# A change to a kernel

A Trainium2 kernel in Tile. Each change is traced through the code before it is run; then its result is given, and at the end why.

## The inputs

From the reference program:

~~~python
D_MODEL = 1024
BATCH = 1
SEQ = 256
DEPTH = 2
HEAD_DIM = 64
SWA_HEADS = 8
SWA_KV_HEADS = 2
SWA_WINDOW = 128
SWA_BLOCK = SWA_WINDOW
RWKV_HEADS = 8
RWKV_DIM = RWKV_HEADS * HEAD_DIM
RWKV_W_LORA = 64
RWKV_A_LORA = 64
RWKV_G_LORA = 128
RWKV_GN_EPS = 64e-5
NSA_HEADS = 16
NSA_KV_HEADS = 4
CMP_LEN = 32
CMP_STRIDE = 16
CMP_HIDDEN = 256
SEL_LEN = 64
N_SEL = 8
NSA_WINDOW = 256
NSA_QBLOCK = 64
N_BRANCH = 3
D_FF = 2816
CONV_WIDTH = 3
NORM_EPS = 1e-6
N_EVEN = (DEPTH + 1) // 2
N_ODD = DEPTH // 2
SWA_Q_COLS = SWA_HEADS * HEAD_DIM
SWA_KV_COLS = SWA_KV_HEADS * HEAD_DIM
SWA_COLS = SWA_Q_COLS + 2 * SWA_KV_COLS
RWKV_SPLITS = (RWKV_DIM, RWKV_DIM, RWKV_DIM, RWKV_W_LORA, RWKV_A_LORA, RWKV_G_LORA)
RWKV_COLS = sum(RWKV_SPLITS)
HY_COLS = SWA_COLS + RWKV_COLS
HY_OUT = SWA_Q_COLS + RWKV_DIM
NSA_KV_COLS = NSA_KV_HEADS * HEAD_DIM
NSA_SPLITS = (NSA_HEADS * HEAD_DIM,) + (NSA_KV_COLS,) * 6 + (NSA_HEADS * N_BRANCH,)
NSA_COLS = sum(NSA_SPLITS)
N_MIXERS = 2
def setup_inputs(seed=0):
    out = dict(first_inputs(seed))
    for name, value in second_inputs(seed + 1).items():
        if name != "x":
            out[name + "_2"] = value
    return out
def setup_inputs(seed=0):
    import zlib
    import numpy as np
    out = dict(_drawn_inputs(seed))
    spreads = {}
    factors = {'swa_sinks': 2.867,
     'rwkv_ln_b': 5.994,
     'nsa_cmp_pos_k': 8.0,
     'ffn_conv_b': 6.701,
     'b_mod_2': 2.996,
     'ssd_conv_b_2': 8.0,
     'ssd_d_2': 8.0,
     'ssd_norm_g_2': 4.263,
     'mla_q_norm_g_2': 8.0,
     'mla_kv_norm_g_2': 8.0,
     'mla_w_uq_2': 2.71,
     'mla_q_head_g_2': 8.0,
     'mla_k_head_g_2': 8.0}
    for name, (base, spread) in spreads.items():
        noise = np.random.default_rng([zlib.crc32(name.encode()), seed]).standard_normal(out[name].shape)
        drawn = base * np.exp(spread * noise) if base else spread * noise
        out[name] = jnp.asarray(drawn.astype(out[name].dtype))
    for name, factor in factors.items():
        out[name] = (out[name] * factor).astype(out[name].dtype)
    return out
~~~

## The kernel

This version passes the check below. Parts that the changes do not touch are left out, as marked.

~~~python
import math
from contextlib import ExitStack
import numpy as np
import concourse.bass as bass
import concourse.tile as tile
from concourse import mybir
F32 = mybir.dt.float32
F32R = mybir.dt.float32r
I32 = mybir.dt.int32
AF = mybir.ActivationFunctionType
ALU = mybir.AluOpType
AX = mybir.AxisListType
PSUM = bass.MemoryType.PSUM
D_MODEL = 1024
T = 256
NC8 = 8
D_FF = 2816
EPS = 1e-6
NEG = -1.0e30
NRAW, NHL, K4, RW = 3, 2, 13, 10
class CB:
    def __init__(self):
        self.parts, self.off, self.n = [], {}, 0
    def add(self, name, a):
        a = np.asarray(a, np.float32).reshape(128, -1)
        self.off[name] = (self.n, a.shape[1])
        self.parts.append(a)
        self.n += a.shape[1]
# ... lines 29 to 71 left out
class Net:
    def __init__(self, ctx, tc, ins):
        self.tc = tc
        self.nc = tc.nc
        self.ins = ins
        self.cp = ctx.enter_context(tc.tile_pool(name="const", bufs=1))
        self.wp = ctx.enter_context(tc.tile_pool(name="weights", bufs=1))
        self.ap = ctx.enter_context(tc.tile_pool(name="acts", bufs=1))
        self.pp = ctx.enter_context(tc.tile_pool(name="psum", bufs=1, space=PSUM))
        self.dp = ctx.enter_context(tc.tile_pool(name="scratch", bufs=1, space=bass.MemoryType.DRAM))
        self.n = 0
        self.cols = {}
        self.consts()
    def uid(self, s):
        self.n += 1
        return f"{s}_{self.n}"
    def mm_ps(self):
        return self.pp.tile([128, 512], F32, name=self.uid("mm"), tag="mm", bufs=4)
    def acc_ps(self):
        return self.pp.tile([128, 512], F32, name=self.uid("ac"), tag="acc", bufs=4)
    def t(self, shape, name, dt=F32):
        n = int(np.prod(shape[1:]))
        tag, bufs = next((f"t{m}", b) for m, b in ((16, 24), (64, 12), (128, 8), (256, 12), (257, 2)) if n <= m)
        if n > 128 and n <= 256:
            tag = "k1"
        return self.ap.tile(list(shape), dt, name=self.uid(name), tag=tag, bufs=bufs)
    def k1(self, shape=(128, 256), dt=F32):
        return self.ap.tile(list(shape), dt, name=self.uid("k1"), tag="k1", bufs=12)
    def k2(self, shape=(128, 512)):
        return self.ap.tile(list(shape), F32, name=self.uid("k2"), tag="k2", bufs=5)
    def k4(self, shape=(128, 1024), dt=F32):
        return self.ap.tile(list(shape), dt, name=self.uid("k4"), tag="k4", bufs=K4)
    def rw(self, shape=(128, 1024)):
        return self.ap.tile(list(shape), F32, name=self.uid("rw"), tag="rw", bufs=RW)
    def consts(self):
        nc = self.nc
        cb = make_consts()
        self.cb = cb
        ct = self.cp.tile([128, cb.n], F32, name="constt")
        nc.sync.dma_start(ct, self.ins["const"])
        self.const = lambda n: ct[:, cb.off[n][0]:cb.off[n][0] + cb.off[n][1]]
        self.ident = self.const("ident")
        self.ones = self.cp.tile([128, 128], F32, name="ones")
        nc.vector.memset(self.ones, 1.0)
        self.mhalf = self.cp.tile([128, 64], F32, name="mhalf")
        nc.gpsimd.memset(self.mhalf, -0.5)
        self.hsel = []
        for h in range(2):
            s = self.cp.tile([128, 128], F32, name=f"hsel{h}")
            nc.vector.memset(s, 0.0)
            hs = slice(h * 64, h * 64 + 64)
            nc.vector.tensor_copy(s[hs, h * 64:h * 64 + 64], self.const("istk")[hs])
            self.hsel.append(s)
        self.sinks = self.cp.tile([128, 8], F32, name="sinks")
        if "swa_sinks" in self.ins:
            nc.sync.dma_start(self.sinks, self.ins["swa_sinks"].to_broadcast([128, 8]))
    def load_cols(self, items):
# ... lines 129 to 143 left out
        for name, ap, n in items:
            self.cols[name] = self.cp.tile([128, n], F32, name="col_" + name)
# ... lines 146 to 153 left out
    def weights(self, parts, n, shape, eng=None):
        nc = self.nc
        raw = self.wp.tile([128, n], F32, name=self.uid("raw"), tag="raw", bufs=NRAW)
        rv = shape(raw)
        for view, ap in parts:
            nc.sync.dma_start(view(rv), ap)
        hi = self.wp.tile([128, n], F32R, name=self.uid("hi"), tag="hi", bufs=NHL)
        lo = self.wp.tile([128, n], F32R, name=self.uid("lo"), tag="lo", bufs=NHL)
# ... lines 162 to 166 left out
        return shape(hi), shape(lo)
    def wchunk(self, W, k0, nk, c0, nc_):
        ap = W[k0 * 128:(k0 + nk) * 128, c0:c0 + nc_].rearrange("(k p) c -> p k c", p=128)
        return self.weights([(lambda v: v, ap)], nk * nc_, lambda x: x.rearrange("p (k c) -> p k c", k=nk))
    def mm3(self, out, wh, wl, ah, al, start, stop, **kw):
        nc = self.nc
        nc.tensor.matmul(out, wh, ah, start=start, stop=False, **kw)
        nc.tensor.matmul(out, wh, al, start=False, stop=False, **kw)
        nc.tensor.matmul(out, wl, ah, start=False, stop=stop, **kw)
    def split(self, src, hi, lo, eng="pool"):
        nc = self.nc
        nc.scalar.copy(hi, src)
        (nc.gpsimd if eng == "pool" else nc.vector).tensor_sub(lo, src, hi.bitcast(F32))
    def hl(self, n):
        m = max(1, n // 4)
        per = n // m
        if per == 2:
            a = self.k4([128, 2, 2, 256], F32R)
            return [a[:, 0, j] for j in range(2)], [a[:, 1, j] for j in range(2)]
        out = []
        for _ in range(2):
            ts_ = [self.k4([128, per, 256], F32R) for _ in range(m)]
            out.append([ts_[j // per][:, j % per] for j in range(n)])
        return out
    def rstd_bc(self, srcs, D=1024, eps=EPS):
        nc = self.nc
        acc = self.k1()
        for i, s in enumerate(srcs):
            if i == 0:
                nc.scalar.activation(acc, s, AF.Square)
            else:
                sq = self.k1()
                nc.scalar.activation(sq, s, AF.Square)
                nc.vector.tensor_add(acc, acc, sq)
        ps = self.mm_ps()
        for tt in range(2):
            nc.tensor.matmul(ps[:, tt * 128:(tt + 1) * 128], acc[:, tt * 128:(tt + 1) * 128], self.ones,
                             start=True, stop=True)
        v = self.t([128, 2], "rs2")
        nc.vector.tensor_scalar(v, ps[:, 0:256:128], 1.0 / D, eps, op0=ALU.mult, op1=ALU.add)
        r = self.t([128, 2], "rs2b")
        nc.gpsimd.tensor_tensor(r, v, self.mhalf[:, :2], op=ALU.pow)
        bc = self.mm_ps()
        for tt in range(2):
            nc.tensor.matmul(bc[:, tt * 128:(tt + 1) * 128], r[:, tt:tt + 1].to_broadcast([128, 128]), self.ident,
                             start=True, stop=True)
        rb = self.k1()
        nc.scalar.copy(rb, bc[:, :256])
        return rb
    def prenorm(self, x, g, tag="h"):
        nc = self.nc
        rb = self.rstd_bc([x[:, c, :] for c in range(8)])
        hh, hl = self.hl(8)
        for c in range(8):
            h = self.k1()
            nc.vector.scalar_tensor_tensor(h, x[:, c, :], g[:, c:c + 1], rb, op0=ALU.mult, op1=ALU.mult)
            self.split(h, hh[c], hl[c], "pool" if c % 2 else "dve")
        return hh, hl
    def postnorm_add(self, x, srcs, g):
        nc = self.nc
        rb = self.rstd_bc(srcs)
        for c in range(8):
            m = self.k1()
            nc.vector.scalar_tensor_tensor(m, srcs[c], g[:, c:c + 1], rb, op0=ALU.mult, op1=ALU.mult)
            (nc.gpsimd if c % 2 else nc.vector).tensor_add(x[:, c, :], x[:, c, :], m)
    def ffn(self, hh, hl, Wa, Wb, Wd, elem):
        nc = self.nc
        acc = [self.acc_ps() for _ in range(4)]
        nfc = D_FF // 128
        ng = nfc // 2
        ups = {}
        def up(g):
            ga = self.wchunk(Wa, 0, 8, g * 256, 256)
            gb = self.wchunk(Wb, 0, 8, g * 256, 256)
            ah, al = self.hl(2)
            for j in range(2):
                ps = []
                for (wh, wl) in (ga, gb):
                    p = self.mm_ps()
                    for k in range(8):
                        c = slice(j * 128, (j + 1) * 128)
                        self.mm3(p[:, :256], wh[:, k, c], wl[:, k, c], hh[k], hl[k], k == 0, k == 7)
                    ps.append(p)
                o = self.k1()
                elem(2 * g + j, ps[0][:, :256], ps[1][:, :256], o)
                self.split(o, ah[j], al[j], "pool")
            ups[g] = (ah, al)
        def down(g, last=False):
            wh, wl = self.wchunk(Wd, g * 2, 2, 0, 1024)
            ah, al = ups.pop(g)
            order = [(j, m) for m in range(8) for j in range(2)] if last else [(j, m) for j in range(2) for m in range(8)]
            for j, m in order:
                c = slice(m * 128, (m + 1) * 128)
                first = g == 0 and j == 0
                self.mm3(acc[m // 2][:, (m % 2) * 256:(m % 2) * 256 + 256], wh[:, j, c], wl[:, j, c],
                         ah[j], al[j], first and m % 2 == 0, g == ng - 1 and j == 1,
                         skip_group_check=True)
        for g in range(ng):
            up(g)
            if g:
                down(g - 1)
        down(ng - 1, True)
        return [acc[m // 2][:, (m % 2) * 256:(m % 2) * 256 + 256] for m in range(8)]
    def conv_ffn(self, x, layer):
        nc, ins = self.nc, self.ins
        cw = [self.cols[f"convw{layer}{i}"] for i in range(3)]
        cb = self.cols[f"convb{layer}"]
        hh, hl = self.prenorm(x, self.cols["ffn_pre"][:, layer * 8:layer * 8 + 8])
        W = ins["ffn_w_up"][layer]
        def elem(j, pa, pb, o):
            c = self.k1()
            nc.scalar.activation(c, pa, AF.Identity, bias=cb[:, j:j + 1], scale=cw[2][:, j:j + 1])
            nc.vector.scalar_tensor_tensor(c[:, 2:], pa[:, :254], cw[0][:, j:j + 1], c[:, 2:], op0=ALU.mult, op1=ALU.add)
            nc.vector.scalar_tensor_tensor(c[:, 1:], pa[:, :255], cw[1][:, j:j + 1], c[:, 1:], op0=ALU.mult, op1=ALU.add)
            gl = self.k1()
            nc.scalar.activation(gl, c, AF.Gelu_apprx_tanh)
            nc.vector.tensor_mul(o, gl, pb)
        m = self.ffn(hh, hl, W[:, :D_FF], W[:, D_FF:], ins["ffn_w_down"][layer], elem)
        self.postnorm_add(x, m, self.cols["ffn_post"][:, layer * 8:layer * 8 + 8])
    def load_x(self, src):
        nc = self.nc
        x = self.ap.tile([128, 8, 256], F32, name="xres", tag="xres", bufs=1)
        for tt in range(2):
            st = self.k4()
            nc.sync.dma_start(st, src[tt * 128:(tt + 1) * 128, :])
            for q in range(2):
                ps = self.mm_ps()
                for c in range(4):
                    nc.tensor.transpose(ps[:, c * 128:(c + 1) * 128], st[:, (q * 4 + c) * 128:(q * 4 + c + 1) * 128], self.ident)
                nc.scalar.copy(x[:, q * 4:q * 4 + 4, tt * 128:(tt + 1) * 128], ps.rearrange("p (c t) -> p c t", c=4))
        return x
    def store_x(self, x, dst):
        nc = self.nc
        for tt in range(2):
            st = self.k4()
            for q in range(2):
                ps = self.mm_ps()
                for c in range(4):
                    nc.tensor.transpose(ps[:, c * 128:(c + 1) * 128], x[:, q * 4 + c, tt * 128:(tt + 1) * 128], self.ident)
                nc.scalar.copy(st[:, q * 512:(q + 1) * 512], ps)
            nc.sync.dma_start(dst[tt * 128:(tt + 1) * 128, :], st)
    def all_cols(self):
        ins = self.ins
        f = lambda nm, r: ins[nm].rearrange(r + " -> (" + r + ")")
        it = [("mix_pre", f("mix_pre_g", "l d"), 16), ("mu", f("rwkv_mu", "l d"), 14)]
        for nm in ("w0", "a0", "k_k", "k_a", "ln_g", "ln_b"):
            it.append((nm, f("rwkv_" + nm, "l d"), 4))
        it.append(("r_k", f("rwkv_r_k", "l h d"), 4))
        for nm in ("mix_post", "ffn_pre", "ffn_post"):
            it.append((nm, f(nm + "_g", "l d"), 16))
        for l in range(2):
            it += [(f"convw{l}{i}", ins["ffn_conv_w"][l, i], 22) for i in range(3)]
            it.append((f"convb{l}", ins["ffn_conv_b"][l], 22))
        it.append(("norm_g", f("norm_g_2", "l s d"), 48))
        it += [(f"bmod{l}", ins["b_mod_2"][l], 72) for l in range(2)]
        it += [(f"ssd_cw{i}", ins["ssd_conv_w_2"][0, i], 32) for i in range(5)]
        it += [("ssd_cb", ins["ssd_conv_b_2"][0], 32), ("ssd_ng", ins["ssd_norm_g_2"][0], 16),
               ("mla_qg", ins["mla_q_norm_g_2"][0], 3), ("mla_kg", ins["mla_kv_norm_g_2"][0], 2)]
        self.load_cols(it)
        self.cond(ins["c_2"][0])
        self.ssd_cols()
    def hybrid(self, x, layer=0):
        nc, ins, col = self.nc, self.ins, self.cols
        C = self.const
        W = ins["hy_w_in"][0]
        hh, hl = self.prenorm(x, col["mix_pre"][:, layer * 8:layer * 8 + 8])
        def fm(wh, wl, c):
            p = self.mm_ps()
            for k in range(8):
                self.mm3(p[:, :256], wh[:, k, c], wl[:, k, c], hh[k], hl[k], k == 0, k == 7)
            return p[:, :256]
        zt = {}
        def mixed(j, p):
            z = self.t([128, 257], "zpad")
            nc.gpsimd.memset(z[:, 0:1], 0.0)
            nc.scalar.copy(z[:, 1:257], p)
            d = self.k1()
            nc.gpsimd.tensor_sub(d, z[:, 0:256], z[:, 1:257])
            return z, d
# ... lines 346 to 355 left out
        nc.scalar.activation(sg, sg, AF.Tanh, scale=0.5)
# ... lines 357 to 376 left out
        ps = [self.acc_ps() for _ in range(4)]
        for hf in range(2):
# ... lines 379 to 389 left out
        wh, wl = self.wchunk(W, 0, 8, 512, 256)
# ... lines 391 to 412 left out
        self.postnorm_add(x, m, col["mix_post"][:, layer * 8:layer * 8 + 8])
    def swa_rows(self, W, k0, v):
        if k0 >= 4:
            return [(v, W[k0 * 128:(k0 + 2) * 128, :].rearrange("(k p) c -> p k c", p=128))]
        out = []
        for half in range(2):
            r0 = half * 256 + k0 * 64
            out.append((v[half * 64:(half + 1) * 64], W[r0:r0 + 128, :].rearrange("(k d) c -> d k c", d=64)))
        return out
    def out_proj(self, oh, ol, W, rows, nk=8):
        acc = [self.acc_ps() for _ in range(4)]
        for k0 in range(0, nk, 2):
            n = 2048
            raw = self.wp.tile([128, n], F32, name=self.uid("raw"), tag="raw", bufs=NRAW)
# ... lines 427 to 437 left out
    def split_w(self, raw, n, shape):
        nc = self.nc
        hi = self.wp.tile([128, n], F32R, name=self.uid("hi"), tag="hi", bufs=NHL)
        lo = self.wp.tile([128, n], F32R, name=self.uid("lo"), tag="lo", bufs=NHL)
        for a in range(0, n, 1024):
            b = min(n, a + 1024)
            nc.scalar.copy(hi[:, a:b], raw[:, a:b])
            nc.vector.tensor_sub(lo[:, a:b], raw[:, a:b], hi[:, a:b].bitcast(F32))
        return shape(hi), shape(lo)
    def wpairs(self, W, k0, nk, c0):
        nc = self.nc
        n = nk * 512
        raw = self.wp.tile([128, n], F32, name=self.uid("raw"), tag="raw", bufs=NRAW)
        nc.sync.dma_start(raw.rearrange("p (k c) -> p k c", k=nk),
                          W[k0 * 128:(k0 + nk) * 128, c0:c0 + 512].rearrange("(k p) c -> p k c", p=128))
        hi = self.wp.tile([128, n], F32R, name=self.uid("hi"), tag="hi", bufs=NHL)
        lo = self.wp.tile([128, n], F32R, name=self.uid("lo"), tag="lo", bufs=NHL)
# ... lines 455 to 514 left out
        nc, C, col = self.nc, self.const, self.cols
        blk = C("blk")
# ... lines 517 to 564 left out
        nc.scalar.activation(wi, cum, AF.Exp, scale=-1.0)
# ... lines 566 to 575 left out
    def rwkv_heads(self, g, rt, kt, kap, bt, vT, cum, bon, g2, sg, out):
        nc, C, col, ident = self.nc, self.const, self.cols, self.ident
        blk, istk = C("blk"), C("istk")
        cs = (2 * g, 2 * g + 1)
# ... lines 580 to 602 left out
        dsc = self.dp.tile([64, 256], F32, name=self.uid("dsc"), tag="dsc", bufs=2)
# ... lines 604 to 621 left out
        msc = self.dp.tile([64, 256], F32, name=self.uid("msc"), tag="msc", bufs=2)
# ... lines 623 to 673 left out
        Z = self.rw([128, 2, 4, 128])
# ... lines 675 to 688 left out
        FH = self.rw([128, 2, 4, 128])
# ... lines 690 to 702 left out
        S = self.rw([128, 4, 4, 64])
        Sb = self.rw([128, 4, 2, 128])
        nc.gpsimd.memset(Sb, 0.0)
        sv = S.rearrange("p q (c h) i -> p q c h i", h=2)
# ... lines 707 to 764 left out
    def lane_ap(t, b):
        return t[b * 8:b * 8 + 8].rearrange("m (i j) -> i m j", i=16)
    def tok_major(self, parts, hh, hl, n):
        ps = [self.acc_ps() for _ in range(2)]
        for tt in range(2):
            ts_ = slice(tt * 128, (tt + 1) * 128)
            for k0, wh, wl in parts:
                for k in range(wh.shape[1]):
                    a = k0 + k
                    o = ps[tt][:, :n]
                    self.nc.tensor.matmul(o, hh[a][:, ts_], wh[:, k], start=a == 0, stop=False)
                    self.nc.tensor.matmul(o, hh[a][:, ts_], wl[:, k], start=False, stop=False)
                    self.nc.tensor.matmul(o, hl[a][:, ts_], wh[:, k], start=False, stop=a == 7)
        return ps
    def nsa(self, x, layer=1):
        nc, ins, col = self.nc, self.ins, self.cols
        C = self.const
        W = ins["nsa_w_in"][0]
        hh, hl = self.prenorm(x, col["mix_pre"][:, layer * 8:layer * 8 + 8])
        def fm(wh, wl, j):
            p = self.mm_ps()
            c = slice(j * 128, (j + 1) * 128)
            for k in range(8):
                self.mm3(p[:, :256], wh[:, k, c], wl[:, k, c], hh[k], hl[k], k == 0, k == 7)
            return p[:, :256]
# ... lines 790 to 855 left out
        self.postnorm_add(x, m, col["mix_post"][:, layer * 8:layer * 8 + 8])
    def nsa_rows(self, W, k0, v):
        pp, r0 = k0 // 4, k0 % 4
        out = []
        for half in range(2):
            a = (8 * pp + 4 * half + r0) * 64
            out.append((v[half * 64:(half + 1) * 64], W[a:a + 128, :].rearrange("(k d) c -> d k c", d=64)))
        return out
    def compress(self, cmp_):
        nc, ins = self.nc, self.ins
        kcz = self.k1([128, 2, 2, 64])
        nc.gpsimd.memset(kcz, 0.0)
        VC = [self.k1([128, 128]) for _ in range(2)]
        for v in VC:
            nc.gpsimd.memset(v, 0.0)
        for i, nm in enumerate("kv"):
# ... lines 872 to 878 left out
            X = self.k4([128, 16, 4, 16])
# ... lines 880 to 889 left out
            for b in range(2):
                raw = self.wp.tile([128, 2048], F32, name=self.uid("raw"), tag="raw", bufs=NRAW)
# ... lines 892 to 925 left out
        bias = C("cmpb").rearrange("p (q h c) -> p q h c", q=2, c=15)[:, qb]
# ... lines 927 to 1012 left out
    def cond(self, c_ap):
        nc = self.nc
        self.load_cols([("cvec", c_ap, 8)])
        c = self.cols["cvec"]
        th = self.t([128, 8], "cth")
        nc.scalar.activation(th, c, AF.Tanh, scale=0.5)
        nc.vector.tensor_scalar(th, th, 0.5, 0.5, op0=ALU.mult, op1=ALU.add)
        self.cnd = self.cp.tile([128, 8], F32, name="cond")
        nc.vector.tensor_mul(self.cnd, c, th)
        self.mod = [self.cp.tile([128, 72], F32, name=f"mod{i}") for i in range(2)]
    def mod_block(self, layer, blk):
        nc, ins = self.nc, self.ins
        W = ins["w_mod_2"][layer]
        acc = self.k4()
        for k0 in range(0, 8, 2):
            raw = self.wp.tile([128, 2048], F32, name=self.uid("raw"), tag="raw", bufs=NRAW)
            rv = raw.rearrange("p (k c) -> p k c", k=2)
            nc.sync.dma_start(rv, W[k0 * 128:(k0 + 2) * 128, blk * 1024:(blk + 1) * 1024].rearrange("(k p) c -> p k c", p=128))
            for k in range(2):
                cs = self.cnd[:, k0 + k:k0 + k + 1]
                if k0 + k == 0:
                    nc.scalar.mul(acc, rv[:, k, :], cs)
                else:
                    nc.vector.scalar_tensor_tensor(acc, rv[:, k, :], cs, acc, op0=ALU.mult, op1=ALU.add)
        for hf in range(2):
            p = self.mm_ps()
            for i in range(4):
                j = hf * 4 + i
                nc.tensor.matmul(p[:, i * 128:(i + 1) * 128], acc[:, j * 128:(j + 1) * 128], self.ones, start=True, stop=True)
            a = blk * 8 + hf * 4
            nc.vector.tensor_add(self.mod[layer][:, a:a + 4], p[:, 0:512:128], self.cols[f"bmod{layer}"][:, a:a + 4])
    def modulate(self, x, layer, sub):
        nc = self.nc
        mod = self.mod[layer]
        sh = mod[:, sub * 24:sub * 24 + 8]
        sc = mod[:, sub * 24 + 8:sub * 24 + 16]
        gs = self.t([128, 8], "gs")
        gi = (layer * 3 + sub) * 8
        nc.vector.scalar_tensor_tensor(gs, sc, 1.0, self.cols["norm_g"][:, gi:gi + 8], op0=ALU.add, op1=ALU.mult)
        rb = self.rstd_bc([x[:, c, :] for c in range(8)])
        hh, hl = self.hl(8)
        for c in range(8):
            h = self.k1()
            nc.vector.scalar_tensor_tensor(h, x[:, c, :], gs[:, c:c + 1], rb, op0=ALU.mult, op1=ALU.mult)
            nc.vector.tensor_scalar(h, h, sh[:, c:c + 1], None, op0=ALU.add)
            self.split(h, hh[c], hl[c], "pool" if c % 2 else "dve")
        return hh, hl
    def gated_add(self, x, srcs, layer, sub, w):
        nc = self.nc
        g = self.t([128, 8], "gcol")
        a = sub * 24 + 16
        nc.vector.tensor_scalar(g, self.mod[layer][:, a:a + 8], w, None, op0=ALU.mult)
        for c in range(8):
            nc.vector.scalar_tensor_tensor(x[:, c, :], srcs[c], g[:, c:c + 1], x[:, c, :], op0=ALU.mult, op1=ALU.add)
    def swiglu(self, x, layer, i):
        nc, ins = self.nc, self.ins
        sub = 2 * i
        hh, hl = self.modulate(x, layer, sub)
        def elem(j, pa, pb, o):
            s = self.k1()
            nc.scalar.activation(s, pa, AF.Silu)
            nc.vector.tensor_mul(o, s, pb)
        m = self.ffn(hh, hl, ins["ffn_w_gate_2"][layer, i], ins["ffn_w_up_2"][layer, i], ins["ffn_w_down_2"][layer, i], elem)
        self.gated_add(x, m, layer, sub, 0.5)
    def ssd(self, x, layer=0):
        nc, ins, col = self.nc, self.ins, self.cols
        C = self.const
        W = ins["ssd_w_in_2"][0]
        Wo = ins["ssd_w_out_2"][0]
        hh, hl = self.modulate(x, layer, 1)
        def fm(wh, wl, c):
            p = self.mm_ps()
            for k in range(8):
                self.mm3(p[:, :256], wh[:, k, c], wl[:, k, c], hh[k], hl[k], k == 0, k == 7)
            return p[:, :256]
        wh, wl = self.wchunk(W, 0, 8, 6208 - 128, 128)
# ... lines 1089 to 1093 left out
        bias, alog = self.dtcols[:, 0:1], self.dtcols[:, 1:2]
# ... lines 1095 to 1118 left out
        scr = self.dp.tile([64, 256], F32, name="cumscr", tag="cumscr", bufs=1)
        nc.sync.dma_start(scr, cu[hs])
        acc = [self.acc_ps() for _ in range(4)]
        cw, cb = self.cw_half, self.cb_half
        def conv(p, j, out):
            c = self.k1()
            w = lambda i: cw[:, i, j:j + 1]
            nc.scalar.activation(c, p, AF.Identity, bias=cb[:, j:j + 1], scale=w(2))
            stt = nc.vector.scalar_tensor_tensor
            stt(c[:, 1:], p[:, :255], w(1), c[:, 1:], op0=ALU.mult, op1=ALU.add)
            stt(c[:, 2:], p[:, :254], w(0), c[:, 2:], op0=ALU.mult, op1=ALU.add)
            stt(c[:, :255], p[:, 1:], w(3), c[:, :255], op0=ALU.mult, op1=ALU.add)
            stt(c[:, :254], p[:, 2:], w(4), c[:, :254], op0=ALU.mult, op1=ALU.add)
            th = self.k1()
            nc.scalar.activation(th, c, AF.Tanh)
            stt(out, th, 1.0, c, op0=ALU.add, op1=ALU.mult)
        st = {}
        def proj(g):
            parts = []
            raw = self.wp.tile([128, 2048], F32, name=self.uid("raw"), tag="raw", bufs=NRAW)
# ... lines 1139 to 1157 left out
        def quad(g):
# ... lines 1159 to 1172 left out
            for ub in range(2):
# ... lines 1174 to 1181 left out
                E = self.rw([128, 4, 2, 128])
# ... lines 1183 to 1192 left out
                M = self.rw([128, 4, 2, 128])
# ... lines 1194 to 1202 left out
            for i in range(2):
# ... lines 1204 to 1209 left out
                j = 2 * g + i
                nc.vector.scalar_tensor_tensor(y[:, i, :], bc[:, 2 + i, :], self.dcol[:, j:j + 1], p, op0=ALU.mult, op1=ALU.add)
                nc.vector.scalar_tensor_tensor(y[:, i, :], y[:, i, :], 0.5, sz[:, i, :], op0=ALU.mult, op1=ALU.mult)
            rb = self.rstd_bc([y[:, i, :] for i in range(2)], D=256)
            ah, al = self.hl(2)
            for i in range(2):
                j = 2 * g + i
                nc.vector.scalar_tensor_tensor(y[:, i, :], y[:, i, :], col["ssd_ng"][:, j:j + 1], rb, op0=ALU.mult, op1=ALU.mult)
                self.split(y[:, i, :], ah[i], al[i])
            st["o", g] = (ah, al)
        def outp(g, last):
            wh, wl = self.wchunk(Wo, g * 2, 2, 0, 1024)
            ah, al = st.pop(("o", g))
            order = [(j, m) for m in range(8) for j in range(2)] if last else [(j, m) for j in range(2) for m in range(8)]
            for j, m in order:
                c = slice(m * 128, (m + 1) * 128)
                self.mm3(acc[m // 2][:, (m % 2) * 256:(m % 2) * 256 + 256], wh[:, j, c], wl[:, j, c], ah[j], al[j],
                         g == 0 and j == 0 and m % 2 == 0, last and j == 1, skip_group_check=True)
# ... lines 1228 to 1238 left out
    def ssd_cols(self):
        nc, ins, col = self.nc, self.ins, self.cols
        self.ones256 = self.cp.tile([128, 256], F32, name="ones256")
        nc.gpsimd.memset(self.ones256, 1.0)
        self.cw_half = self.cp.tile([128, 5, 32], F32, name="cwh")
        self.cb_half = self.cp.tile([128, 32], F32, name="cbh")
        for i in range(5):
            nc.vector.tensor_scalar(self.cw_half[:, i, :], col[f"ssd_cw{i}"], 0.5, None, op0=ALU.mult)
        nc.vector.tensor_scalar(self.cb_half, col["ssd_cb"], 0.5, None, op0=ALU.mult)
        self.dtcols = self.cp.tile([128, 2], F32, name="dtcols")
        nc.sync.dma_start(self.dtcols[64:128, 0:1], ins["ssd_dt_bias_2"][0].rearrange("a (h o) -> (a h) o", o=1))
        nc.sync.dma_start(self.dtcols[64:128, 1:2], ins["ssd_a_log_2"][0].rearrange("a (h o) -> (a h) o", o=1))
        self.dcol = self.cp.tile([128, 16], F32, name="dcol")
        d = ins["ssd_d_2"]
        for h in range(2):
            nc.sync.dma_start(self.dcol[h * 64:h * 64 + 64, :], bass.AP(tensor=d.tensor, offset=d.offset + h, ap=[[0, 64], [2, 16]]))
    def rope_tables(self, positions):
# ... lines 1256 to 1260 left out
        sc = self.cp.tile([128, 2, 2, 16], F32, name="sincos")
# ... lines 1262 to 1283 left out
    def mla(self, x, layer=1):
        nc, ins, col = self.nc, self.ins, self.cols
        W = ins["mla_w_in_2"][0]
        hh, hl = self.modulate(x, layer, 1)
        pq = [self.acc_ps() for _ in range(2)]
        pk = [self.acc_ps() for _ in range(2)]
        for k0, nk in ((0, 3), (3, 3), (6, 2)):
# ... lines 1291 to 1314 left out
        sv = ss.rearrange("p (t i) -> p t i", i=2)
# ... lines 1316 to 1337 left out
        self.rope_tables(ins["positions_2"])
        def up(Wu, i0, n, c0, cn, tt, wh, wl):
            p = self.mm_ps()
            ts_ = slice(tt * 128, (tt + 1) * 128)
            for k in range(n):
                o = p[:, :cn]
                nc.tensor.matmul(o, lh[i0 + k][:, ts_], wh[:, k, c0:c0 + cn], start=k == 0, stop=False)
                nc.tensor.matmul(o, lh[i0 + k][:, ts_], wl[:, k, c0:c0 + cn], start=False, stop=False)
                nc.tensor.matmul(o, ll[i0 + k][:, ts_], wh[:, k, c0:c0 + cn], start=False, stop=k == n - 1)
            return p[:, :cn]
# ... lines 1348 to 1436 left out
        self.gated_add(x, m, layer, 1, 1.0)
    def rope(self, o1, o2, x1, x2, cs, sn, shape):
        nc = self.nc
        n = shape[1] * shape[2]
        t = [self.t([128, 64], "ropet")[:, :n].rearrange("p (a b) -> p a b", a=shape[1]) for _ in range(4)]
        nc.vector.tensor_tensor(t[0], x1, cs, op=ALU.mult)
        nc.vector.tensor_tensor(t[1], x2, sn, op=ALU.mult)
        nc.vector.tensor_tensor(o1, t[0], t[1], op=ALU.subtract)
        nc.vector.tensor_tensor(t[2], x2, cs, op=ALU.mult)
        nc.vector.tensor_tensor(t[3], x1, sn, op=ALU.mult)
        nc.vector.tensor_tensor(o2, t[2], t[3], op=ALU.add)
_INS = ['x', 'mix_pre_g', 'mix_post_g', 'ffn_pre_g', 'ffn_post_g', 'hy_w_in', 'hy_w_out', 'swa_sinks', 'rwkv_mu',
# ... lines 1449 to 1455 left out
def body(tc, ins, out):
    with ExitStack() as ctx:
        n = Net(ctx, tc, ins)
        x = n.load_x(ins["x"][0])
        n.all_cols()
        n.hybrid(x, 0)
        n.conv_ffn(x, 0)
        n.nsa(x, 1)
        n.conv_ffn(x, 1)
        for i in range(2):
            for b in range(9):
                n.mod_block(i, b)
            n.swiglu(x, i, 0)
            if i == 0:
                n.ssd(x, 0)
            else:
                n.mla(x, 1)
            n.swiglu(x, i, 1)
        n.store_x(x, out[0])
def kernel(**inputs):
    import concourse.bacc as bacc
    from concourse.bass_utils import run_bass_kernel_spmd
    nc = bacc.Bacc("TRN2", target_bir_lowering=False, num_devices=1)
    arrays, ins = {}, {}
    consts = np.concatenate(make_consts().parts, 1)
    for name in _INS + ["const"]:
        a = np.ascontiguousarray(consts if name == "const" else inputs[name])
        arrays[f"in_{name}_dram"] = a
        ins[name] = nc.dram_tensor(f"in_{name}_dram", a.shape, mybir.dt.from_np(a.dtype), kind="ExternalInput").ap()
    out = nc.dram_tensor("out_0_dram", (1, T, D_MODEL), F32, kind="ExternalOutput").ap()
    with tile.TileContext(nc) as tc:
        body(tc, ins, out)
    r = run_bass_kernel_spmd(nc, [arrays], core_ids=[0])
    return r.results[0]["out_0_dram"]
~~~

## The check

Each version is built for the chip and then run in the instruction-level simulator with its race detector on. The run must end, and the outputs must be finite and agree with the reference within bounds. A version can fail by a data race, a semaphore race, a deadlock, NaN or inf, wrong values, a read of memory that it has not written, or a refusal by the build. The simulator fills memory that was never written with NaN and refuses most reads of bytes that still belong to an earlier tile. Tile gives a tile its slot at its first write; tiles of one tag take their slots in the order in which the code first writes them, while other ready work may be reordered; a deadlock over slots is found when the kernel is built. The race detector takes semaphore waits and drains, with what follows from them, as order. Queue order serves between TensorE's matmuls and transposes, except in the row-tile case below; on another engine it does not order a compute instruction's write after an earlier compute instruction's read, whatever the distance. It also counts as data races, when nothing orders them, two engines on one PSUM bank and 32-partition quadrant, reads included; two matmuls from different row tiles of one tiling mode into one bank and quadrant; and two Pool instructions in which different Q7 cores both read or both write the same 16 partitions, the cores being counted from each operand's start partition. A wait on an engine's compute instruction covers its earlier compute instructions. Most reads of SBUF or PSUM bytes last written under another tensor's name are refused, padding included.

## Change 1, to the kernel above

~~~diff
--- before.py
+++ after.py
@@ -80,6 +80,7 @@
         self.pp = ctx.enter_context(tc.tile_pool(name="psum", bufs=1, space=PSUM))
         self.dp = ctx.enter_context(tc.tile_pool(name="scratch", bufs=1, space=bass.MemoryType.DRAM))
         self.n = 0
+        self.bg, self.bg_rate = [], 0
         self.cols = {}
         self.consts()
     def uid(self, s):
@@ -101,6 +102,8 @@
         return self.ap.tile(list(shape), F32, name=self.uid("k2"), tag="k2", bufs=5)
     def k4(self, shape=(128, 1024), dt=F32):
         return self.ap.tile(list(shape), dt, name=self.uid("k4"), tag="k4", bufs=K4)
+    def u4(self, n):
+        return self.ap.tile([128, 4, n], F32R, name=self.uid("u4"), tag="u4", bufs=4)
     def rw(self, shape=(128, 1024)):
         return self.ap.tile(list(shape), F32, name=self.uid("rw"), tag="rw", bufs=RW)
     def consts(self):
@@ -188,7 +191,7 @@
             ts_ = [self.k4([128, per, 256], F32R) for _ in range(m)]
             out.append([ts_[j // per][:, j % per] for j in range(n)])
         return out
-    def rstd_bc(self, srcs, D=1024, eps=EPS):
+    def rstd(self, srcs, D=1024, eps=EPS):
         nc = self.nc
         acc = self.k1()
         for i, s in enumerate(srcs):
@@ -198,7 +201,7 @@
                 sq = self.k1()
                 nc.scalar.activation(sq, s, AF.Square)
                 nc.vector.tensor_add(acc, acc, sq)
-        ps = self.mm_ps()
+        ps = self.acc_ps()
         for tt in range(2):
             nc.tensor.matmul(ps[:, tt * 128:(tt + 1) * 128], acc[:, tt * 128:(tt + 1) * 128], self.ones,
                              start=True, stop=True)
@@ -206,74 +209,125 @@
         nc.vector.tensor_scalar(v, ps[:, 0:256:128], 1.0 / D, eps, op0=ALU.mult, op1=ALU.add)
         r = self.t([128, 2], "rs2b")
         nc.gpsimd.tensor_tensor(r, v, self.mhalf[:, :2], op=ALU.pow)
-        bc = self.mm_ps()
+        return r
+    def rstd_bc(self, srcs, D=1024, eps=EPS):
+        nc = self.nc
+        r = self.rstd(srcs, D, eps)
+        bc = self.acc_ps()
         for tt in range(2):
             nc.tensor.matmul(bc[:, tt * 128:(tt + 1) * 128], r[:, tt:tt + 1].to_broadcast([128, 128]), self.ident,
                              start=True, stop=True)
         rb = self.k1()
         nc.scalar.copy(rb, bc[:, :256])
-        return rb
-    def prenorm(self, x, g, tag="h"):
-        nc = self.nc
-        rb = self.rstd_bc([x[:, c, :] for c in range(8)])
+        return rb, r
+    def pre_u(self, x, g, shift=None):
+        nc = self.nc
+        n = 258 if shift is not None else 256
+        tiles = [[self.u4(n) for _ in range(2)] for _ in range(2)]
+        uh = [tiles[0][c // 4][:, c % 4] for c in range(8)]
+        ul = [tiles[1][c // 4][:, c % 4] for c in range(8)]
+        for c in range(8):
+            h, l = uh[c][:, :256], ul[c][:, :256]
+            nc.scalar.mul(h, x[:, c, :], g[:, c:c + 1])
+            nc.vector.scalar_tensor_tensor(l, x[:, c, :], g[:, c:c + 1], h.bitcast(F32), op0=ALU.mult, op1=ALU.subtract)
+        if shift is not None:
+            for b in range(2):
+                sv = shift[:, b * 4:b * 4 + 4].rearrange("p (c o) -> p c o", o=1).to_broadcast([128, 4, 2])
+                h, l = tiles[0][b][:, :, 256:258], tiles[1][b][:, :, 256:258]
+                nc.gpsimd.tensor_copy(h, sv)
+                nc.gpsimd.tensor_tensor(l, sv, h.bitcast(F32), op=ALU.subtract)
+        return uh, ul
+    def pre_h(self, x, g, rb, shift=None):
+        nc = self.nc
         hh, hl = self.hl(8)
         for c in range(8):
             h = self.k1()
             nc.vector.scalar_tensor_tensor(h, x[:, c, :], g[:, c:c + 1], rb, op0=ALU.mult, op1=ALU.mult)
+            if shift is not None:
+                nc.vector.tensor_scalar(h, h, shift[:, c:c + 1], None, op0=ALU.add)
             self.split(h, hh[c], hl[c], "pool" if c % 2 else "dve")
         return hh, hl
+    def prenorm(self, x, g):
+        rb, _ = self.rstd_bc([x[:, c, :] for c in range(8)])
+        return self.pre_h(x, g, rb)
     def postnorm_add(self, x, srcs, g):
         nc = self.nc
-        rb = self.rstd_bc(srcs)
+        rb, _ = self.rstd_bc(srcs)
         for c in range(8):
             m = self.k1()
             nc.vector.scalar_tensor_tensor(m, srcs[c], g[:, c:c + 1], rb, op0=ALU.mult, op1=ALU.mult)
             (nc.gpsimd if c % 2 else nc.vector).tensor_add(x[:, c, :], x[:, c, :], m)
-    def ffn(self, hh, hl, Wa, Wb, Wd, elem):
-        nc = self.nc
-        acc = [self.acc_ps() for _ in range(4)]
-        nfc = D_FF // 128
-        ng = nfc // 2
+    def ffn(self, x, g, shift, Wa, Wb, Wd, elem):
+        nc = self.nc
+        ng = D_FF // 256
         ups = {}
-        def up(g):
-            ga = self.wchunk(Wa, 0, 8, g * 256, 256)
-            gb = self.wchunk(Wb, 0, 8, g * 256, 256)
+        uh, ul = self.pre_u(x, g, shift)
+        nu = 258 if shift is not None else 256
+        h = []
+        def tile_mms(p, w, j, ah, al, n):
+            for k in range(8):
+                c = slice(j * 128, (j + 1) * 128)
+                self.mm3(p[:, :n], w[0][:, k, c], w[1][:, k, c], ah[k], al[k], k == 0, k == 7)
+        def up(g_):
+            ws = [self.wchunk(W, 0, 8, g_ * 256, 256) for W in (Wa, Wb)]
             ah, al = self.hl(2)
+            if g_ == 0:
+                ps = [[self.mm_ps() for _ in range(2)] for _ in range(2)]
+                for k in range(8):
+                    for j in range(2):
+                        for i in range(2):
+                            c = slice(j * 128, (j + 1) * 128)
+                            self.mm3(ps[j][i][:, :nu], ws[i][0][:, k, c], ws[i][1][:, k, c], uh[k], ul[k], k == 0, k == 7)
+                rb, _ = self.rstd_bc([x[:, c, :] for c in range(8)])
             for j in range(2):
-                ps = []
-                for (wh, wl) in (ga, gb):
-                    p = self.mm_ps()
-                    for k in range(8):
-                        c = slice(j * 128, (j + 1) * 128)
-                        self.mm3(p[:, :256], wh[:, k, c], wl[:, k, c], hh[k], hl[k], k == 0, k == 7)
-                    ps.append(p)
                 o = self.k1()
-                elem(2 * g + j, ps[0][:, :256], ps[1][:, :256], o)
+                if g_ == 0:
+                    s = None
+                    if shift is not None:
+                        s = self.t([128, 2], "ffs")
+                        for i in range(2):
+                            nc.vector.tensor_copy(s[:, i:i + 1], ps[j][i][:, 256:257])
+                    elem(j, ps[j][0][:, :256], ps[j][1][:, :256], o, (rb, s))
+                else:
+                    pj = [self.mm_ps() for _ in range(2)]
+                    for i in range(2):
+                        tile_mms(pj[i], ws[i], j, h[0], h[1], 256)
+                    elem(2 * g_ + j, pj[0][:, :256], pj[1][:, :256], o, None)
                 self.split(o, ah[j], al[j], "pool")
-            ups[g] = (ah, al)
-        def down(g, last=False):
-            wh, wl = self.wchunk(Wd, g * 2, 2, 0, 1024)
-            ah, al = ups.pop(g)
+            if g_ == 0:
+                h.extend(self.pre_h(x, g, rb, shift))
+            ups[g_] = (ah, al)
+        def down(g_, last=False):
+            wh, wl = self.wchunk(Wd, g_ * 2, 2, 0, 1024)
+            ah, al = ups.pop(g_)
             order = [(j, m) for m in range(8) for j in range(2)] if last else [(j, m) for j in range(2) for m in range(8)]
             for j, m in order:
                 c = slice(m * 128, (m + 1) * 128)
-                first = g == 0 and j == 0
+                first = g_ == 0 and j == 0
                 self.mm3(acc[m // 2][:, (m % 2) * 256:(m % 2) * 256 + 256], wh[:, j, c], wl[:, j, c],
-                         ah[j], al[j], first and m % 2 == 0, g == ng - 1 and j == 1,
+                         ah[j], al[j], first and m % 2 == 0, g_ == ng - 1 and j == 1,
                          skip_group_check=True)
-        for g in range(ng):
-            up(g)
-            if g:
-                down(g - 1)
+        up(0)
+        up(1)
+        acc = [self.acc_ps() for _ in range(4)]
+        down(0)
+        self.background()
+        for g_ in range(2, ng):
+            up(g_)
+            down(g_ - 1)
+            self.background()
         down(ng - 1, True)
         return [acc[m // 2][:, (m % 2) * 256:(m % 2) * 256 + 256] for m in range(8)]
     def conv_ffn(self, x, layer):
         nc, ins = self.nc, self.ins
         cw = [self.cols[f"convw{layer}{i}"] for i in range(3)]
         cb = self.cols[f"convb{layer}"]
-        hh, hl = self.prenorm(x, self.cols["ffn_pre"][:, layer * 8:layer * 8 + 8])
         W = ins["ffn_w_up"][layer]
-        def elem(j, pa, pb, o):
+        def elem(j, pa, pb, o, scale):
+            if scale is not None:
+                t = self.k1()
+                nc.vector.tensor_mul(t, scale[0], pa)
+                pa = t
             c = self.k1()
             nc.scalar.activation(c, pa, AF.Identity, bias=cb[:, j:j + 1], scale=cw[2][:, j:j + 1])
             nc.vector.scalar_tensor_tensor(c[:, 2:], pa[:, :254], cw[0][:, j:j + 1], c[:, 2:], op0=ALU.mult, op1=ALU.add)
@@ -281,8 +335,18 @@
             gl = self.k1()
             nc.scalar.activation(gl, c, AF.Gelu_apprx_tanh)
             nc.vector.tensor_mul(o, gl, pb)
-        m = self.ffn(hh, hl, W[:, :D_FF], W[:, D_FF:], ins["ffn_w_down"][layer], elem)
+            if scale is not None:
+                nc.vector.tensor_mul(o, o, scale[0])
+        m = self.ffn(x, self.cols["ffn_pre"][:, layer * 8:layer * 8 + 8], None, W[:, :D_FF], W[:, D_FF:],
+                     ins["ffn_w_down"][layer], elem)
         self.postnorm_add(x, m, self.cols["ffn_post"][:, layer * 8:layer * 8 + 8])
+    def background(self):
+        for _ in range(self.bg_rate):
+            if self.bg:
+                self.bg.pop(0)()
+    def finish_background(self, n=0):
+        while len(self.bg) > n:
+            self.bg.pop(0)()
     def load_x(self, src):
         nc = self.nc
         x = self.ap.tile([128, 8, 256], F32, name="xres", tag="xres", bufs=1)
@@ -1020,43 +1084,43 @@
         self.cnd = self.cp.tile([128, 8], F32, name="cond")
         nc.vector.tensor_mul(self.cnd, c, th)
         self.mod = [self.cp.tile([128, 72], F32, name=f"mod{i}") for i in range(2)]
-    def mod_block(self, layer, blk):
-        nc, ins = self.nc, self.ins
-        W = ins["w_mod_2"][layer]
-        acc = self.k4()
-        for k0 in range(0, 8, 2):
-            raw = self.wp.tile([128, 2048], F32, name=self.uid("raw"), tag="raw", bufs=NRAW)
-            rv = raw.rearrange("p (k c) -> p k c", k=2)
-            nc.sync.dma_start(rv, W[k0 * 128:(k0 + 2) * 128, blk * 1024:(blk + 1) * 1024].rearrange("(k p) c -> p k c", p=128))
-            for k in range(2):
-                cs = self.cnd[:, k0 + k:k0 + k + 1]
-                if k0 + k == 0:
-                    nc.scalar.mul(acc, rv[:, k, :], cs)
-                else:
-                    nc.vector.scalar_tensor_tensor(acc, rv[:, k, :], cs, acc, op0=ALU.mult, op1=ALU.add)
-        for hf in range(2):
-            p = self.mm_ps()
-            for i in range(4):
-                j = hf * 4 + i
-                nc.tensor.matmul(p[:, i * 128:(i + 1) * 128], acc[:, j * 128:(j + 1) * 128], self.ones, start=True, stop=True)
-            a = blk * 8 + hf * 4
-            nc.vector.tensor_add(self.mod[layer][:, a:a + 4], p[:, 0:512:128], self.cols[f"bmod{layer}"][:, a:a + 4])
-    def modulate(self, x, layer, sub):
-        nc = self.nc
+    def queue_mod(self, layer):
+        nc = self.nc
+        W = self.ins["w_mod_2"][layer]
+        st = {}
+        def part(blk, k):
+            raw = self.rw()
+            nc.sync.dma_start(raw, W[k * 128:(k + 1) * 128, blk * 1024:(blk + 1) * 1024])
+            cs = self.cnd[:, k:k + 1]
+            if k == 0:
+                st[0] = self.rw()
+                nc.scalar.mul(st[0], raw, cs)
+            else:
+                nc.vector.scalar_tensor_tensor(st[0], raw, cs, st[0], op0=ALU.mult, op1=ALU.add)
+        def total(blk):
+            acc = st[0]
+            for hf in range(2):
+                p = self.mm_ps()
+                for i in range(4):
+                    j = hf * 4 + i
+                    nc.tensor.matmul(p[:, i * 128:(i + 1) * 128], acc[:, j * 128:(j + 1) * 128], self.ones, start=True, stop=True)
+                a = blk * 8 + hf * 4
+                nc.vector.tensor_add(self.mod[layer][:, a:a + 4], p[:, 0:512:128], self.cols[f"bmod{layer}"][:, a:a + 4])
+        for blk in range(9):
+            for k in range(8):
+                self.bg.append(lambda blk=blk, k=k: part(blk, k))
+            self.bg.append(lambda blk=blk: total(blk))
+    def mod_cols(self, layer, sub):
         mod = self.mod[layer]
-        sh = mod[:, sub * 24:sub * 24 + 8]
-        sc = mod[:, sub * 24 + 8:sub * 24 + 16]
         gs = self.t([128, 8], "gs")
         gi = (layer * 3 + sub) * 8
-        nc.vector.scalar_tensor_tensor(gs, sc, 1.0, self.cols["norm_g"][:, gi:gi + 8], op0=ALU.add, op1=ALU.mult)
-        rb = self.rstd_bc([x[:, c, :] for c in range(8)])
-        hh, hl = self.hl(8)
-        for c in range(8):
-            h = self.k1()
-            nc.vector.scalar_tensor_tensor(h, x[:, c, :], gs[:, c:c + 1], rb, op0=ALU.mult, op1=ALU.mult)
-            nc.vector.tensor_scalar(h, h, sh[:, c:c + 1], None, op0=ALU.add)
-            self.split(h, hh[c], hl[c], "pool" if c % 2 else "dve")
-        return hh, hl
+        self.nc.vector.scalar_tensor_tensor(gs, mod[:, sub * 24 + 8:sub * 24 + 16], 1.0, self.cols["norm_g"][:, gi:gi + 8],
+                                            op0=ALU.add, op1=ALU.mult)
+        return gs, mod[:, sub * 24:sub * 24 + 8]
+    def modulate(self, x, layer, sub):
+        gs, sh = self.mod_cols(layer, sub)
+        rb, _ = self.rstd_bc([x[:, c, :] for c in range(8)])
+        return self.pre_h(x, gs, rb, sh)
     def gated_add(self, x, srcs, layer, sub, w):
         nc = self.nc
         g = self.t([128, 8], "gcol")
@@ -1067,12 +1131,21 @@
     def swiglu(self, x, layer, i):
         nc, ins = self.nc, self.ins
         sub = 2 * i
-        hh, hl = self.modulate(x, layer, sub)
-        def elem(j, pa, pb, o):
+        gs, sh = self.mod_cols(layer, sub)
+        def elem(j, pa, pb, o, scale):
             s = self.k1()
-            nc.scalar.activation(s, pa, AF.Silu)
-            nc.vector.tensor_mul(o, s, pb)
-        m = self.ffn(hh, hl, ins["ffn_w_gate_2"][layer, i], ins["ffn_w_up_2"][layer, i], ins["ffn_w_down_2"][layer, i], elem)
+            if scale is None:
+                nc.scalar.activation(s, pa, AF.Silu)
+                nc.vector.tensor_mul(o, s, pb)
+            else:
+                rb, sc = scale
+                t = self.k1()
+                nc.vector.tensor_mul(t, rb, pa)
+                nc.scalar.activation(s, t, AF.Silu, bias=sc[:, 0:1])
+                t = self.k1()
+                nc.vector.tensor_mul(t, rb, pb)
+                nc.vector.scalar_tensor_tensor(o, t, sc[:, 1:2], s, op0=ALU.add, op1=ALU.mult)
+        m = self.ffn(x, gs, sh, ins["ffn_w_gate_2"][layer, i], ins["ffn_w_up_2"][layer, i], ins["ffn_w_down_2"][layer, i], elem)
         self.gated_add(x, m, layer, sub, 0.5)
     def ssd(self, x, layer=0):
         nc, ins, col = self.nc, self.ins, self.cols
@@ -1210,7 +1283,7 @@
                 j = 2 * g + i
                 nc.vector.scalar_tensor_tensor(y[:, i, :], bc[:, 2 + i, :], self.dcol[:, j:j + 1], p, op0=ALU.mult, op1=ALU.add)
                 nc.vector.scalar_tensor_tensor(y[:, i, :], y[:, i, :], 0.5, sz[:, i, :], op0=ALU.mult, op1=ALU.mult)
-            rb = self.rstd_bc([y[:, i, :] for i in range(2)], D=256)
+            rb, _ = self.rstd_bc([y[:, i, :] for i in range(2)], D=256)
             ah, al = self.hl(2)
             for i in range(2):
                 j = 2 * g + i
@@ -1458,19 +1531,21 @@
         n = Net(ctx, tc, ins)
         x = n.load_x(ins["x"][0])
         n.all_cols()
+        n.queue_mod(0)
         n.hybrid(x, 0)
+        n.bg_rate = 4
         n.conv_ffn(x, 0)
         n.nsa(x, 1)
         n.conv_ffn(x, 1)
-        for i in range(2):
-            for b in range(9):
-                n.mod_block(i, b)
-            n.swiglu(x, i, 0)
-            if i == 0:
-                n.ssd(x, 0)
-            else:
-                n.mla(x, 1)
-            n.swiglu(x, i, 1)
+        n.finish_background()
+        n.queue_mod(1)
+        n.swiglu(x, 0, 0)
+        n.ssd(x, 0)
+        n.swiglu(x, 0, 1)
+        n.finish_background()
+        n.swiglu(x, 1, 0)
+        n.mla(x, 1)
+        n.swiglu(x, 1, 1)
         n.store_x(x, out[0])
 def kernel(**inputs):
     import concourse.bacc as bacc
~~~

### Trace

1. The hunks in order:
- `Net.__init__`: `self.bg`, `self.bg_rate`, Python state only.
- `u4(n)`: new SBUF tag "u4" in pool "acts", 4 slots of `[128, 4, n]` F32R, n 256 or 258.
- `rstd_bc` is split into `rstd` and `rstd_bc`; both PSUM tiles move from tag "mm" to tag "acc" (4 bufs each); it returns `rb, r`.
- `pre_u`, `pre_h`, `prenorm`: raw products into u4, normalised ones into k4.
- `postnorm_add`: unpacks the pair.
- `ffn`: group 0 uses unnormalised operands with four mm tiles; `acc` is taken after `up(1)`.
- `conv_ffn`, `swiglu`: `elem` gains `scale`.
- `background`, `finish_background`, `queue_mod`: modulation work on tags rw and mm.
- `mod_cols`, `modulate`: regrouped.
- `quad`: unpacks the pair. `body`: new order of calls.

2. Space for "u4". The larger tile holds 4 * 258 * 4 = 4128 bytes per partition, so 4 slots add 16512 bytes. `NRAW, NHL, K4, RW = 3, 2, 13, 10` stays, and no tag is dropped. Does the total still fit? The growth is not small, so the sum is due.

3. Sum of the printed tags, bytes per partition:
- weights: raw 3 * 8192 = 24576; hi and lo 2 * 2 * 8192 = 32768; together 57344.
- acts: k4 13 * 4096 = 53248; rw 10 * 4096 = 40960; k1 12 * 1024 = 12288; k2 5 * 2048 = 10240; xres 8192; t16 24 * 64 = 1536; t64 12 * 256 = 3072; t128 8 * 512 = 4096; t257 2 * 1028 = 2056; together 135688.

The two come to 193032 before the const pool.

4. Const pool without `constt`: ones 512, mhalf 256, hsel 1024, sinks 32, ones256 1024, cwh 640, cbh 128, dtcols 8, dcol 64, sincos 256, cond 32, two mods 576, in all 4552. Columns from `all_cols`: 16 + 14 + 24 + 4 + 48 + 176 + 48 + 144 + 160 + 32 + 16 + 3 + 2 + 8 (cvec) = 695 floats, 2780 bytes. That makes 7332, and a running total of 200364 before the change, without `constt`. `make_consts` is left out, so `cb.n` is unknown, but it includes at least ident (128 floats) and istk (64 floats, given its copy into a 64-wide slice): 768 bytes or more.

5. With u4: 200364 + 16512 = 216876, plus at least 768, or 217644. The Trainium skill's SBUF page gives 224 KiB active less 16 KiB of descriptor scratch, about 208 KiB, which is 212992. The excess is at least 4652 bytes. The old code, at 200364 plus `constt`, fits for any `constt` up to 12628 bytes, so the sum agrees with its passing.

6. Correction to the certainty of step 5: a tag costs nothing unless some tile uses it, and no printed line calls `k2` or asks `t` for 65 to 128 elements. Without t128 the bound is 213548, still above 212992. Without k2 it falls to 207404 with t128 kept, which could fit. The callers would be in left-out parts; `y[:, i, :]` and `sz[:, i, :]` in `quad` are indexed as two rows, apparently of 256 columns, the size of a k2 tile, but the allocating lines are not printed. The overflow is therefore strong rather than proved.

7. PSUM slots in `rstd`. The lines are `ps = self.acc_ps()` and later `bc = self.acc_ps()`, with 4 slots in tag "acc". In `up(0)` the four mm tiles `ps[j][i]` are live while `rstd_bc` runs, and `acc` is taken only after `up(1)`. Inside `ffn` the statistics thus find acc slots free, and this call closes.

8. What of `postnorm_add`? In `conv_ffn`, `m = self.ffn(...)` returns eight slices of four acc tiles, which fill all four slots. Then `rb, _ = self.rstd_bc(srcs)` asks for a fifth acc tile. Its first write is the matmul of `acc[:, tt * 128:...]` by `self.ones`. One of the four must be released first, but each is still to be read by `scalar_tensor_tensor(m, srcs[c], g[:, c:c + 1], rb, ...)`. That read needs `rb`, which needs `bc`, which needs `r`, which needs `ps`. The cycle does not depend on the schedule: the fifth tile waits for the release, and the release waits for the fifth tile. In the old code `ps` came from tag mm, whose slots are free there. This is a deadlock over slots, found when the kernel is built, if building gets that far.

9. `ssd` takes `acc = [self.acc_ps() for _ in range(4)]` before `quad`, and `quad` calls `rstd_bc` while `outp` still accumulates into those tiles. The same cycle stands there.

10. `pre_u` operands: ScalarE writes h as F32R, VectorE subtracts with `h.bitcast(F32)`, and Pool writes columns 256:258 in SBUF only. With `shift` None the tile is 256 wide and `nu` is 256, so no unwritten column is read. With shift, 258 columns fit one bank (1032 bytes). Column 256 holds the shift times the weights, and `s` copies it to SBUF. This closes.

11. Algebra of group 0: for the gate, `rb * pa + sc[:, 0:1]` under Silu; for the up branch, `(t + sc[:, 1:2]) * s`. In `conv_ffn`, `t = scale[0] * pa` precedes the convolution, and the result is multiplied by `scale[0]` for pb. Both agree with normalising first, since the per-token scale commutes with the matmul.

12. Background: layer 0 queues 9 * 9 = 81 closures. `ffn` calls `background` 1 + 9 = 10 times at rate 4, so 40 run per call and the two conv calls run 80. `finish_background` runs the last before `swiglu(x, 0, 0)` reads `self.mod[0]`. For layer 1, two swiglus run 80, and the last runs before layer 1 is used. `st[0]` holds one rw slot across calls to `nsa` or `ssd`, whose rw use is partly left out; that is not decided here.

13. Ranking. Two build-time faults stand out. The slot cycle of step 8 follows wholly from printed lines. The overflow of step 5 rests on tag k2 being used. Pool space is settled before the tiles inside can be scheduled, so the overflow, if present, is met first. The passing code sits close to the limit and the change adds 16512 bytes with no reduction elsewhere. The forecast is that the build will refuse the acts pool for lack of space, with the deadlock in `postnorm_add` as the outcome should the space suffice.

Verdict before the run: the build refuses it (chance of passing: 2 in 100).

### Result

The version was refused by the build.

~~~text
ValueError: Not enough space for pool "acts" with 148.6875 kb per partition, max_allocated=0 in MemoryType.SB. There was 132.75 kb per partition left
  Pool allocated at kernel.py:79
  line 1562, in kernel: body(tc, ins, out)
  line 1530, in body: with ExitStack() as ctx:
~~~

## Trying a fix

Step 5 found it: acts needs 148.6875 kb (152256 bytes, t257 padded), 132.75 kb remains, so 16320 bytes are missing. The live u4 tiles fit among the 13 k4 slots; one raw buffer less pays for wider slots. Steps 8 and 9 need mm statistics outside ffn.

~~~diff
--- before.py
+++ after.py
@@ -18,5 +18,5 @@
 EPS = 1e-6
 NEG = -1.0e30
-NRAW, NHL, K4, RW = 3, 2, 13, 10
+NRAW, NHL, K4, RW = 2, 2, 13, 10
 class CB:
     def __init__(self):
@@ -104,5 +104,5 @@
         return self.ap.tile(list(shape), dt, name=self.uid("k4"), tag="k4", bufs=K4)
     def u4(self, n):
-        return self.ap.tile([128, 4, n], F32R, name=self.uid("u4"), tag="u4", bufs=4)
+        return self.ap.tile([128, 4, n], F32R, name=self.uid("u4"), tag="k4", bufs=K4)
     def rw(self, shape=(128, 1024)):
         return self.ap.tile(list(shape), F32, name=self.uid("rw"), tag="rw", bufs=RW)
@@ -192,5 +192,5 @@
             out.append([ts_[j // per][:, j % per] for j in range(n)])
         return out
-    def rstd(self, srcs, D=1024, eps=EPS):
+    def rstd(self, srcs, D=1024, eps=EPS, take=None):
         nc = self.nc
         acc = self.k1()
@@ -202,5 +202,5 @@
                 nc.scalar.activation(sq, s, AF.Square)
                 nc.vector.tensor_add(acc, acc, sq)
-        ps = self.acc_ps()
+        ps = (take or self.mm_ps)()
         for tt in range(2):
             nc.tensor.matmul(ps[:, tt * 128:(tt + 1) * 128], acc[:, tt * 128:(tt + 1) * 128], self.ones,
@@ -211,8 +211,8 @@
         nc.gpsimd.tensor_tensor(r, v, self.mhalf[:, :2], op=ALU.pow)
         return r
-    def rstd_bc(self, srcs, D=1024, eps=EPS):
-        nc = self.nc
-        r = self.rstd(srcs, D, eps)
-        bc = self.acc_ps()
+    def rstd_bc(self, srcs, D=1024, eps=EPS, take=None):
+        nc = self.nc
+        r = self.rstd(srcs, D, eps, take)
+        bc = (take or self.mm_ps)()
         for tt in range(2):
             nc.tensor.matmul(bc[:, tt * 128:(tt + 1) * 128], r[:, tt:tt + 1].to_broadcast([128, 128]), self.ident,
@@ -279,5 +279,5 @@
                             c = slice(j * 128, (j + 1) * 128)
                             self.mm3(ps[j][i][:, :nu], ws[i][0][:, k, c], ws[i][1][:, k, c], uh[k], ul[k], k == 0, k == 7)
-                rb, _ = self.rstd_bc([x[:, c, :] for c in range(8)])
+                rb, _ = self.rstd_bc([x[:, c, :] for c in range(8)], take=self.acc_ps)
             for j in range(2):
                 o = self.k1()
~~~

The acts pool falls to 136160 bytes, with 144128 left after raw drops to two slots. Group 0 holds four u4, four normalised and at most two gate tiles in 13 k4 slots. Statistics inside ffn keep acc, the others take mm, which ends both PSUM cycles. The main risk is st[0], which keeps an rw slot through nsa and ssd, whose full rw demand is not printed; two raw slots in left-out code are a smaller one. Chance of passing: 70 in 100.

The patched version passed the check.

The pass confirms that the space now suffices and that `st[0]` in rw, the forecast's main risk, causes no deadlock; nothing ran on a chip. The patch cures the space fault and keeps group 0, but gives up the third raw slot and the acc statistics outside `ffn`. Sharing k4 leaves only 224 bytes missing, so one `t64` slot less, 256 bytes, would also make the pool fit; whether the code runs with 11 such slots is untested. The mm hunks were not tested alone, and the cycle in `ssd` and the safety of two raw slots rest partly on left-out lines.

## Why change 1 failed

The deciding rule is that a pool reserves, for each tag, bufs times its padded largest tile, whatever is live at once. It comes from the documentation, and the message's figures confirm it. Before the change no tag "u4" existed, and the acts pool, 135744 bytes with padding, fitted into the 135936 left by 192 bytes.

On a chip. The build refuses this version, so no program exists and nothing reaches a chip.

The trace in hindsight. The forecast was right, for the right cause: steps 2 to 5 decided it.

Steps 3 to 6 omit the 32-byte padding, so their running totals come out up to 308 bytes low, though the "at least" bounds still hold. Step 3's "2 * 1028 = 2056" is 2112, so acts is 135744, not "135688". Step 5's "any `constt` up to 12628 bytes" is at least 308 too high: 56 more in acts and 252 more on the const tiles listed.

Step 6 rested on left-out lines, whether k2 and the 128-float tag are used. The message settles it: 148.6875 KiB is reached only with both counted.

The slot cycle of steps 8 and 9 was never run. It follows from the printed lines for `conv_ffn`; for `ssd`, step 9 states it too firmly, since the order of the `quad` and `outp` calls is in left-out lines. The patched version takes mm tiles at both places. Step 12's rw question is answered for the patched version, which leaves rw and `queue_mod` as they were and passed.

To carry over. When a change adds a pool tag, add its bufs times the padded largest tile to the sum of every tag in that pool, and compare it with what the earlier pools leave; where that sum was nearly full, even a shared tag whose slots grow by 32 bytes can need space elsewhere.
